# A change to a kernel

A Trainium2 kernel in Tile. Each change is traced through the code before it is run; then its result is given, and at the end why.

## The inputs

From the reference program:

~~~python
D_MODEL = 1024
BATCH = 1
SEQ = 256
DEPTH = 2
N_HEADS = 8
N_KV_HEADS = 2
HEAD_DIM = 64
Q_PER_KV = N_HEADS // N_KV_HEADS
ATTN_WIDTH = N_HEADS * HEAD_DIM
KV_WIDTH = N_KV_HEADS * HEAD_DIM
N_BRANCH = 3
CMP_LEN = 32
CMP_STRIDE = 16
CMP_HIDDEN = 128
SEL_LEN = 64
SEL_TOPK = 16
N_LOCAL_SEL = 2
WINDOW = 512
Q_BLOCK = 64
CONV_WIDTH = D_MODEL // 2
CONV_KERNEL = 31
MIX_WIDTH = ATTN_WIDTH + CONV_WIDTH
IN_WIDTH = ATTN_WIDTH + 6 * KV_WIDTH + N_HEADS * N_BRANCH + 2 * CONV_WIDTH
ROPE_THETA = 500000.0
ROPE_DIM = HEAD_DIM // 4
D_FF = 7 * D_MODEL // 2
N_EXPERTS = 8
TOP_K = 2
MOE_BLOCK = 128
EPS = 1e-6
kernel_name = "hybrid_nsa_conformer_moe"
_drawn_inputs = setup_inputs
def setup_inputs(seed: int = 0) -> dict:
    key = jax.random.key(seed)
    keys = list(jax.random.split(key, 32))
    def nrm(i, shape, scale):
        return scale * jax.random.normal(keys[i], shape, jnp.float32)
    n_dense = (DEPTH + 1) // 2
    n_moe = DEPTH // 2
    x = nrm(0, (BATCH, SEQ, D_MODEL), 1.0)
    offsets = jax.random.randint(keys[1], (BATCH, 1), 0, 2048, dtype=jnp.int32)
    positions = offsets + jnp.arange(SEQ, dtype=jnp.int32)[None, :]
    return {
        "x": x,
        "positions": positions,
        "attn_norm_g": 1.0 + nrm(2, (DEPTH, D_MODEL), 0.02),
        "ffn_norm_g": 1.0 + nrm(3, (DEPTH, D_MODEL), 0.02),
        "w_in": nrm(4, (DEPTH, D_MODEL, IN_WIDTH), D_MODEL ** -0.5),
        "w_out": nrm(5, (DEPTH, MIX_WIDTH, D_MODEL), MIX_WIDTH ** -0.5),
        "q_norm_g": 1.0 + nrm(6, (DEPTH, HEAD_DIM), 0.02),
        "k_norm_g": 1.0 + nrm(7, (DEPTH, N_BRANCH, HEAD_DIM), 0.02),
        "cmp_pos_k": nrm(8, (DEPTH, CMP_LEN, HEAD_DIM), 0.1),
        "cmp_w1_k": nrm(9, (DEPTH, CMP_LEN * HEAD_DIM, CMP_HIDDEN), (CMP_LEN * HEAD_DIM) ** -0.5),
        "cmp_w2_k": nrm(10, (DEPTH, CMP_HIDDEN, HEAD_DIM), CMP_HIDDEN ** -0.5),
        "cmp_pos_v": nrm(11, (DEPTH, CMP_LEN, HEAD_DIM), 0.1),
        "cmp_w1_v": nrm(12, (DEPTH, CMP_LEN * HEAD_DIM, CMP_HIDDEN), (CMP_LEN * HEAD_DIM) ** -0.5),
        "cmp_w2_v": nrm(13, (DEPTH, CMP_HIDDEN, HEAD_DIM), CMP_HIDDEN ** -0.5),
        "conv_w": nrm(14, (DEPTH, CONV_KERNEL, CONV_WIDTH), CONV_KERNEL ** -0.5),
        "conv_b": nrm(15, (DEPTH, CONV_WIDTH), 0.02),
        "conv_ln_g": 1.0 + nrm(16, (DEPTH, CONV_WIDTH), 0.02),
        "conv_ln_b": nrm(17, (DEPTH, CONV_WIDTH), 0.02),
        "ffn_w_gate": nrm(18, (n_dense, D_MODEL, D_FF), D_MODEL ** -0.5),
        "ffn_w_up": nrm(19, (n_dense, D_MODEL, D_FF), D_MODEL ** -0.5),
        "ffn_w_down": nrm(20, (n_dense, D_FF, D_MODEL), D_FF ** -0.5),
        "moe_router": nrm(21, (n_moe, D_MODEL, N_EXPERTS), D_MODEL ** -0.5),
        "moe_w_gate": nrm(22, (n_moe, N_EXPERTS, D_MODEL, D_FF), D_MODEL ** -0.5),
        "moe_w_up": nrm(23, (n_moe, N_EXPERTS, D_MODEL, D_FF), D_MODEL ** -0.5),
        "moe_w_down": nrm(24, (n_moe, N_EXPERTS, D_FF, D_MODEL), D_FF ** -0.5),
    }
def setup_inputs(seed=0):
    import zlib
    import numpy as np
    out = dict(_drawn_inputs(seed))
    spreads = {}
    factors = {'q_norm_g': 5.735, 'k_norm_g': 4.23, 'cmp_pos_k': 7.492, 'conv_ln_b': 3.154}
    for name, (base, spread) in spreads.items():
        noise = np.random.default_rng([zlib.crc32(name.encode()), seed]).standard_normal(out[name].shape)
        drawn = base * np.exp(spread * noise) if base else spread * noise
        out[name] = jnp.asarray(drawn.astype(out[name].dtype))
    for name, factor in factors.items():
        out[name] = (out[name] * factor).astype(out[name].dtype)
    return out
~~~

## The kernel

This version passes the check below. Parts that the changes do not touch are left out, as marked.

~~~python
import math
from contextlib import ExitStack
import numpy as np
import concourse.bass as bass
import concourse.tile as tile
from concourse import mybir
from concourse.bass import ds
from concourse._compat import with_exitstack
F32 = mybir.dt.float32
F32R = mybir.dt.float32r
I32 = mybir.dt.int32
BF16 = mybir.dt.bfloat16
# ... lines 13 to 16 left out
P = 128
D = 1024
S = 256
NB = 2
DK = 8
HEADS = 8
KV = 2
G = 4
HD = 64
NCMP = 15
CMP_LEN = 32
CONV_K = 31
FF = 3584
NE = 8
# ... lines 31 to 33 left out
INV_FREQ = (np.float32(500000.0) ** (np.float32(-2.0) * np.arange(8, dtype=np.float32)
                                     / np.float32(16.0))).astype(np.float32)
TWO_PI_HI = 6.28125
TWO_PI_MID = 1.93500518798828125e-3
TWO_PI_LO = 3.0199159819e-7
MAGIC = 12582912.0
TINY = 1.1754943508222875e-38
# ... lines 41 to 53 stand in the diff
def trunk(ctx: ExitStack, tc: tile.TileContext, x, positions, attn_norm_g, ffn_norm_g, w_in, w_out,
          q_norm_g, k_norm_g, cmp_pos_k, cmp_w1_k, cmp_w2_k, cmp_pos_v, cmp_w1_v, cmp_w2_v,
          conv_w, conv_b, conv_ln_g, conv_ln_b, ffn_w_gate, ffn_w_up, ffn_w_down,
          moe_router, moe_w_gate, moe_w_up, moe_w_down, out):
    nc = tc.nc
    DEPTH = w_in.shape[0]
    const = ctx.enter_context(tc.tile_pool(name="const", bufs=1))
    par = ctx.enter_context(tc.tile_pool(name="par", bufs=1))
    rawp = ctx.enter_context(tc.tile_pool(name="rawp", bufs=RAW))
    wp = ctx.enter_context(tc.tile_pool(name="wp", bufs=WB))
    keep = ctx.enter_context(tc.tile_pool(name="keep", bufs=1))
    act2 = ctx.enter_context(tc.tile_pool(name="act2", bufs=2))
    nsm = ctx.enter_context(tc.tile_pool(name="nsm", bufs=2))
# ... lines 67 to 73 left out
    def bank_b(name="mb"):
        return pb.tile([P, 512], F32, name=name, tag="mb")
    def acc_bank(name="acc"):
        return pacc.tile([P, 2, 512], F32, name=name, tag="acc")
    def w_rows(w, k0, nk, c0, ncol):
        return w[k0 * P:(k0 + nk) * P, c0:c0 + ncol].rearrange("(k p) c -> p k c", p=P)
    def in_items(layer):
        w = w_in[layer]
        its = [(w_rows(w, 0, DK, 512, 256), DK, 256)]
        def conv_in(pair):
# ... lines 84 to 90 stand in the diff
        for w in (wg, wu):
            its += [(w_rows(w, kk * 4, 4, fc * 512, 512), 4, 512) for kk in range(2)]
        return its
    def down_items(wd, fc):
        return [(w_rows(wd, fc * 4 + kk * 2, 2, 0, D), 2, D) for kk in range(2)]
    items = []
    for layer in range(DEPTH):
# ... lines 98 to 104 left out
        for ws in sets:
# ... lines 106 to 111 left out
    class Stream:
        def __init__(self):
            self.raws, self.parts, self.loaded, self.split = {}, [], 0, 0
        def load(self, upto):
            while self.loaded < min(upto, len(items)):
                src, na, nn = items[self.loaded]
# ... lines 118 to 121 left out
        def convert(self, upto):
            while self.split < min(upto, 2 * len(items)):
                ri, half = divmod(self.split, 2)
                if half == 0:
                    self.load(ri + RAW)
                _, na, nn = items[ri]
                per = na // 2
                r = self.raws[ri][:, half * per:(half + 1) * per]
                h = wp.tile([P, per, nn], F32R, name="wh", tag="wh")
                lo = wp.tile([P, per, nn], F32R, name="wl", tag="wl")
# ... lines 132 to 137 left out
        def take(self, ahead=WB):
            if not self.parts:
                self.convert(self.split + 1)
            g, h, lo = self.parts.pop(0)
            self.convert(g + ahead)
            return h, lo
        def more(self, n=1):
            self.convert(self.split + n)
        def take_group(self, n):
            return [self.take(WB - j) for j in range(n)]
    stream = Stream()
    side = []
    def run_side(n=1):
        for _ in range(min(n, len(side))):
# ... lines 152 to 184 left out
    ident = const.tile([P, P], F32, name="ident")
    nc.vector.tensor_scalar(ident, jp, 0.0, None, op0=ALU.is_equal)
# ... lines 187 to 195 left out
        nc.vector.tensor_tensor(lo, src, hi.bitcast(F32), op=ALU.subtract)
    def mm3(dst, ah, al, bh, bl, start, stop, skip=False):
        nc.tensor.matmul(dst, ah, bh, start=start, stop=False, skip_group_check=skip)
        nc.tensor.matmul(dst, ah, bl, start=False, stop=False, skip_group_check=skip)
        nc.tensor.matmul(dst, al, bh, start=False, stop=stop, skip_group_check=skip)
# ... lines 201 to 209 left out
    class Norm:
# ... lines 211 to 215 left out
        def scale(self, b):
# ... lines 217 to 225 left out
        def turn(self, b, banks):
            t = self.xn[b] = nsm.tile([P, D], F32, name="xn")
            for n in range(2):
                ns = slice(n * 512, (n + 1) * 512)
                nc.vector.scalar_tensor_tensor(t[:, ns], xt[:, b, ns], self.rs[:, b:b + 1], self.g[:, ns],
                                               op0=ALU.mult, op1=ALU.mult)
            for n in range(2):
                ks, bs = slice(n * 4, n * 4 + 4), slice(b * P, (b + 1) * P)
                transpose_split(t[:, n * 512:(n + 1) * 512], self.hi[:, ks, bs], self.lo[:, ks, bs],
                                banks[n])
    crow, posr, wgt, w2, kg, qg, cw, cw5, posT, wgH, wgL = ({} for _ in range(11))
    later = {}
# ... lines 238 to 264 left out
    def setup_rope():
# ... lines 266 to 268 left out
        def rope_table(n, cols, posi, name):
# ... lines 270 to 284 left out
            cs = const.tile([n, cols, 2, 8], F32, name=name + "cs")
# ... lines 286 to 293 left out
    def setup_masks():
        cmask = const.tile([P, 2, P], F32, name="cmask")
        nc.vector.memset(cmask[:, 0], 0.0)
        nc.vector.tensor_scalar(cmask[:, 1], upper, BIG, None, op0=ALU.mult)
        swapm = const.tile([P, P], F32, name="swapm")
        nc.vector.tensor_tensor(swapm, jp, jp, op=ALU.mult)
        nc.vector.tensor_scalar(swapm, swapm, 4096.0, None, op0=ALU.is_equal)
        cmpm = const.tile([P, NB, 16], F32, name="cmpm")
        nc.vector.tensor_scalar(cmpm, cend, 0.0, BIG, op0=ALU.is_gt, op1=ALU.mult)
# ... lines 303 to 305 left out
        hm = const.tile([P, HEADS], F32, name="hm")
        hm2 = const.tile([P, HEADS], F32, name="hm2")
        nc.vector.tensor_scalar(hm, hq, 0.0, None, op0=ALU.is_ge)
        nc.vector.tensor_scalar(hm2, hq, 16.0, None, op0=ALU.is_lt)
        nc.vector.tensor_tensor(hm, hm, hm2, op=ALU.mult)
        nc.vector.tensor_scalar(ltm, ltm, 0.0, None, op0=ALU.is_gt)
        later.update(cmask=cmask, swapm=swapm, cmpm=cmpm, cvalid=cvalid, hm=hm)
    def setup_q(layer):
        nc.vector.tensor_scalar(qg[layer], qg[layer], -0.125, None, op0=ALU.mult)
    def setup_layer(layer):
        n = str(layer)
        cw[layer] = par.tile([P, 4, 34], F32, name="cw" + n, tag="cw")
        cw5[layer] = par.tile([P, 4, 34], F32, name="cw5" + n, tag="cw5")
# ... lines 319 to 322 left out
        nc.vector.tensor_scalar(cw5[layer], cw[layer], 0.5, None, op0=ALU.mult)
        wgH[layer] = par.tile([P, DK, 24], F32R, name="wgH" + n, tag="wgH")
        wgL[layer] = par.tile([P, DK, 24], F32R, name="wgL" + n, tag="wgL")
# ... lines 326 to 331 left out
        for half in range(2):
            r = slice(half * 64, half * 64 + 64)
            nc.vector.tensor_copy(posT[layer][r], pp[r, :, half * 16:half * 16 + 16])
    def rope(sm, v, cs, sn):
# ... lines 336 to 344 left out
        nc.vector.tensor_tensor(v[:, :, :16], t1, t2, op=ALU.add)
    pending = None
    for layer in range(DEPTH):
        phase = ExitStack()
        act = phase.enter_context(tc.tile_pool(name="attn", bufs=1))
        sm = phase.enter_context(tc.tile_pool(name="attn_sm", bufs=2))
        def t2k(shape, name, dtype=F32):
            return sm.tile(shape, dtype, name=name, tag="t2k", bufs=T2)
        if layer == 0:
            load_params(0, t2k, nc.gpsimd)
        hT, hTL = act_pair("hT")
# ... lines 356 to 361 stand in the diff
        stream.more()
        nrm.turn(0, (bank_a, bank_a))
        if layer:
            nrm.scale(1)
        stream.more()
        pq = [bank_b("pq") for _ in range(NB)]
        ws = []
        for k in range(DK):
            ws.append(stream.take(0))
            if k == 3:
                stream.more()
                nrm.turn(1, (bank_a, bank_a))
                stream.more()
# ... lines 375 to 380 stand in the diff
        cos_c, sin_c = later["cmp"]
        qT = act.tile([P, HEADS, S], F32R, name="qT", tag="qT")
        qss = [sm.tile([P, HEADS], F32, name="qss") for _ in range(NB)]
        qn, qst = {}, {}
        def q_square(b):
            sq = t2k([P, HEADS, HD], "qsq")
            nc.scalar.activation(sq.rearrange("p h d -> p (h d)"), pq[b], AF.Square)
            nc.vector.tensor_reduce(qss[b], sq, AX.X, ALU.add)
            rsqrt_mean(qss[b], qss[b], HD)
        def q_rope(b):
            qn[b] = t2k([P, HEADS, HD], "qn")
            nc.vector.tensor_tensor(qn[b], pq[b].rearrange("p (h d) -> p h d", h=HEADS),
                                    qg[layer][:, None, :].to_broadcast([P, HEADS, HD]), op=ALU.mult)
            rope(sm, qn[b], cos_t[:, b], sin_t[:, b])
        def q_split(b):
            for half in range(2):
                hs = slice(half * G, half * G + G)
                v = qn[b][:, hs]
                nc.vector.tensor_tensor(v, v, qss[b][:, hs, None].to_broadcast([P, G, HD]), op=ALU.mult)
                t = qst[b, half] = t2k([P, G, 2, HD], "qst", F32R)
                nc.scalar.copy(t[:, :, 0], v)
            for half in range(2):
                t = qst[b, half]
                nc.vector.tensor_tensor(t[:, :, 1], qn[b][:, half * G:half * G + G], t[:, :, 0].bitcast(F32),
                                        op=ALU.subtract)
        def q_turn(b, half):
            pt = bank_b("pqT").rearrange("p (g t) -> p g t", g=G)
            src = qst[b, half].bitcast(F32)
# ... lines 409 to 424 stand in the diff
        cvg = nsm.tile([P, D], F32, name="cvg", tag="xn").rearrange("p (c t) -> p c t", c=4)
        def glu(pair, pu):
            for c in range(2):
                th = t2k([P, S], "th")
# ... lines 429 to 449 stand in the diff
            nd = NDT[pair]
# ... lines 451 to 499 stand in the diff
        def k_square(b):
            sq = t2k([P, 2, P], "ksq")
            nc.scalar.activation(sq, pkh[b][:, :, 0].rearrange("p s h d -> p s (h d)"), AF.Square)
            nc.vector.tensor_reduce(kss[b], sq.rearrange("p s (h d) -> p (s h) d", h=KV), AX.X, ALU.add)
            rsqrt_mean(kss[b], kss[b], HD)
        def k_rope(b):
            kn = kns[b] = t2k([P, 4, HD], "kn")
            nc.vector.tensor_tensor(kn.rearrange("p (s h) d -> p s h d", s=2), pkh[b][:, :, 0],
                                    kg[layer][:, 1:3, None, :].to_broadcast([P, 2, KV, HD]), op=ALU.mult)
            nc.scalar.copy(v_sb[:, b], pkh[b][:, :, 1].rearrange("p s h d -> p s (h d)"))
            rope(sm, kn, cos_t[:, b], sin_t[:, b])
        def k_split(b):
            kn = kns[b]
            nc.vector.tensor_tensor(kn, kn, kss[b][:, :, None].to_broadcast([P, 4, HD]), op=ALU.mult)
            kn = kn[:, :, None, :].to_broadcast([P, 4, 2, HD])
            t = kst[b] = [t2k([P, 4, 2, HD], "kst", F32R) for _ in range(2)]
            nc.scalar.copy(t[0], kn)
            nc.vector.tensor_tensor(t[1], kn, t[0].bitcast(F32), op=ALU.subtract)
        def k_turn(b, part):
            pt = bank_a("pkT").rearrange("p (a t) -> p a t", a=4)
            src = kst[b][part].bitcast(F32)
# ... lines 521 to 528 stand in the diff
        st = {}
        steps = [(0, h, 2) for h in range(0, HEADS, 2)] + [(1, h, 1) for h in range(HEADS)]
        def scores(i):
            b, h0, hs = steps[i]
            nk = (b + 1) * P
            pss = bank_a("pss").rearrange("p (h s k) -> p h s k", h=hs, s=2)
            sc2 = t2k([P, 512], "sc2").rearrange("p (h s k) -> p h s k", h=hs, s=2)
            nm = sm.tile([P, hs, 2], F32, name="nm", bufs=4)
            for j in range(hs):
                h = h0 + j
                for part in range(2):
                    nc.tensor.matmul(pss[:, j], qT[:, h, b * P:(b + 1) * P], kT[:, part, :, h // G, :nk],
                                     start=(part == 0), stop=(part == 1))
# ... lines 542 to 596 stand in the diff
        kcT = act.tile([P, KV, 2, 16], F32R, name="kcT")
        vblk = act.tile([P, HEADS, HD], F32, name="vblk")
        cmp_t = {}
        def cmp_hidden(q):
            if q == 0:
                cmp_t["ph"] = bank_b("ph").rearrange("p (i n) -> p i n", i=2)
            i = q // 2
            for li in range(q % 2 * 8, q % 2 * 8 + 8):
                nc.tensor.matmul(cmp_t["ph"][:, i, :31], w1[i][:, li], blk[:, i, li, :31],
                                 start=(li == 0), stop=(li == 15))
        def cmp_gelu():
            ph = cmp_t["ph"]
# ... lines 609 to 624 left out
        def cmp_heads():
# ... lines 626 to 631 left out
            nc.tensor.matmul(pv[:, :HD], hr.rearrange("p k g n -> p (k g n)"), w2[layer][:, 1], start=True, stop=True)
            kc = sm.tile([16, KV, HD], F32, name="kc", bufs=1)
            nc.gpsimd.memset(kc, 0.0)
            nc.vector.tensor_scalar(kc[:NCMP], pkc[:NCMP, :P].rearrange("p (h d) -> p h d", h=KV), 0.5, None,
                                    op0=ALU.mult)
            sq = sm.tile([NCMP, KV, HD], F32, name="kcsq", tag="kcd", bufs=1)
            nc.vector.tensor_tensor(sq, kc[:NCMP], kc[:NCMP], op=ALU.mult)
            ss = sm.tile([NCMP, KV], F32, name="kcss")
            nc.vector.tensor_reduce(ss, sq, AX.X, ALU.add)
            rsqrt_mean(ss, ss, HD)
# ... lines 642 to 648 stand in the diff
            nc.vector.tensor_tensor(kc, kc, ss[:, :, None].to_broadcast([NCMP, KV, HD]), op=ALU.mult)
            nc.vector.tensor_tensor(kc, kc, kg[layer][:NCMP, 0][:, None, :].to_broadcast([NCMP, KV, HD]),
                                    op=ALU.mult)
            rope(sm, kc, cos_c[:, 0], sin_c[:, 0])
            kcd = cmp_t["kcd"] = sm.tile([16, KV, 2, HD], F32, name="kcd", bufs=1)
            nc.vector.tensor_copy(kcd, cmp_t["kc"][:, :, None, :].to_broadcast([16, KV, 2, HD]))
        def cmp_keys():
            pt = bank_b("pkc")[:, :32].rearrange("p (k n) -> p k n", k=KV)
            for kv in range(KV):
                nc.tensor.transpose(pt[:, kv], cmp_t["kcd"][:, kv].rearrange("p c d -> p (c d)"),
# ... lines 659 to 665 stand in the diff
            for c in range(4):
                nc.tensor.transpose(ptp[:, c], pr[:, c * P:(c + 1) * P], ident)
            prT = t2k([P, 4, P], "prT")
            nc.scalar.copy(prT, ptp)
            st[i] = prT
        def values(i):
            b, h0, hs = steps[i]
            if h0 == 0:
                pos[b] = acc_bank("po")
            prT = st.pop(i).rearrange("p (h s c) t -> p h s c t", h=hs, s=2)
            for j in range(hs):
                h = h0 + j
                kv = h // G
                for s in range(2):
                    for c in range(b + 1):
                        nc.tensor.matmul(pos[b][:, s, h * HD:(h + 1) * HD], prT[:, j, s, c],
                                         v_sb[:, c, s, kv * HD:(kv + 1) * HD], start=(c == 0), stop=(c == b))
        cst = {}
        def cmp_scores(b):
            psc = bank_b("psc")[:, :2 * P].rearrange("p (h a n) -> p h a n", h=HEADS, a=2)
# ... lines 686 to 692 stand in the diff
            nc.vector.tensor_tensor(sc, sc, mn[:, :, None].to_broadcast([P, HEADS, 16]), op=ALU.subtract)
            pcm = sm.tile([P, HEADS, 16], F32, name="pcmp")
            nc.scalar.activation(pcm, sc, AF.Exp, scale=-1.0)
            cst[b] = pcm
        def cmp_probs(b):
            pcm = cst[b]
            ptc = bank_b("ptc")
            nc.tensor.transpose(ptc[:, :P], pcm.rearrange("p h n -> p (h n)"), ident)
            pcT = sm.tile([P, P], F32, name="pcT")
            nc.scalar.copy(pcT, ptc[:, :P])
            nc.vector.tensor_reduce(rsum[b][:, :, 0], pcm, AX.X, ALU.add)
            cfc = sm.tile([P, HEADS], F32, name="cfc")
            nc.vector.tensor_scalar(cfc, rsum[b][:, :, 0], TINY, None, op0=ALU.max)
            nc.vector.reciprocal(cfc, cfc)
            nc.vector.tensor_tensor(cfc, cfc, gates[b][:, :, 0], op=ALU.mult)
            cst[b] = pcT, cfc
        def cmp_values(b):
            pcT, cfc = cst.pop(b)
            poc = bank_b("poc")
            nc.tensor.matmul(poc, pcT, vblk.rearrange("p h d -> p (h d)"), start=True, stop=True)
            o2 = t2k([P, HEADS, HD], "o2")
            nc.vector.tensor_tensor(o2, poc.rearrange("p (h d) -> p h d", h=HEADS),
                                    cfc[:, :, None].to_broadcast([P, HEADS, HD]), op=ALU.mult)
            nc.vector.tensor_tensor(ob[b], ob[b], o2, op=ALU.add)
        def join(b):
            cf = sm.tile([P, HEADS, 2], F32, name="cf")
            nc.vector.tensor_scalar(cf, rsum[b][:, :, 1:], TINY, None, op0=ALU.max)
            nc.vector.reciprocal(cf, cf)
            nc.vector.tensor_tensor(cf, cf, gates[b][:, :, 1:], op=ALU.mult)
            for s in range(2):
                o = t2k([P, HEADS, HD], "o2") if s else ob[b]
                nc.vector.tensor_tensor(o, pos[b][:, s].rearrange("p (h d) -> p h d", h=HEADS),
                                        cf[:, :, s:s + 1].to_broadcast([P, HEADS, HD]), op=ALU.mult)
                if s:
                    nc.vector.tensor_tensor(ob[b], ob[b], o, op=ALU.add)
        def turn(b):
# ... lines 729 to 739 stand in the diff
            nc.scalar.activation(mean, pm[:, :S], AF.Copy, scale=1.0 / 512)
            sqv = act.tile([P, 4, S], F32, name="sqv", tag="a4")
            for c in range(0, 4, 2):
                nc.vector.tensor_tensor(cv[:, c:c + 2], cv[:, c:c + 2], mean[:, None, :].to_broadcast([P, 2, S]),
                                        op=ALU.subtract)
                nc.scalar.activation(sqv[:, c:c + 2], cv[:, c:c + 2], AF.Square)
            ln["sq"] = sqv
        def ln_var():
            pv = bank_b("pvar")
            for b in range(NB):
                for c in range(4):
                    nc.tensor.matmul(pv[:, b:b + 1], ln["sq"][:, c, b * P:(b + 1) * P], ones[:, 0:1],
                                     start=(c == 0), stop=(c == 3))
            rv = sm.tile([P, NB], F32, name="rv")
            rsqrt_mean(rv, pv[:, :NB], 512)
            ln["rv"] = rv
        def ln_scale():
            pr = bank_b("prs")
            for b in range(NB):
                nc.tensor.matmul(pr[:, b * P:(b + 1) * P], ln["rv"][:, b:b + 1].to_broadcast([P, P]), ident,
# ... lines 760 to 814 stand in the diff
                nc.vector.tensor_tensor(xt[:, b], xt[:, b], pout[b].rearrange("p n d -> p (n d)"), op=ALU.add)
            manual.close()
            break
        phase = ctx.enter_context(ExitStack())
        act = phase.enter_context(tc.tile_pool(name="mixer", bufs=1))
        mx2 = phase.enter_context(tc.tile_pool(name="mixer2", bufs=2))
        sm = phase.enter_context(tc.tile_pool(name="mixer_sm", bufs=2))
        hT, hTL = act_pair("hF")
        i = layer // 2
        hid = {}
        if layer % 2 == 0:
# ... lines 826 to 836 left out
            def params_in():
                setup_q(layer + 1)
                setup_layer(layer + 1)
                later["rtH"] = par.tile([P, DK, NE], F32R, name="rtH")
                later["rtL"] = par.tile([P, DK, NE], F32R, name="rtL")
                evac_split(later["rtH"], later["rtL"], rt)
            def ffn_in(fc, beside=None):
                banks = []
                for bank in (bank_a, bank_b):
                    pbk = [bank("pgu").rearrange("p (i t) -> p i t", i=2) for _ in range(2)]
                    for k in range(DK):
                        if beside and bank is bank_a and k in (3, 5):
                            beside(k // 2 - 1)
                        wh, wl = stream.take()
# ... lines 851 to 863 left out
            def ffn_first():
                pg = [bank_a("pgt") for _ in range(NB)]
                ws = []
# ... lines 867 to 878 left out
                pu = [bank_b("put") for _ in range(NB)]
                for k in range(DK):
                    w = stream.take()
                    for b in range(NB):
                        token_mm(pu[b], w, b, k)
                        if k < 1:
                            sgs.append(sm.tile([P, 512], F32, name="sgt", tag="sg"))
# ... lines 886 to 893 left out
            def ffn_out(fc):
# ... lines 895 to 906 left out
                else:
                    ws = stream.take_group(4)
# ... lines 909 to 947 left out
        for b in range(NB):
            other = lg[:, b][:, None, :].to_broadcast([P, NE, NE])
            own = lg[:, b][:, :, None].to_broadcast([P, NE, NE])
            gt = sm.tile([P, NE, NE], F32, name="gt")
# ... lines 952 to 963 left out
        slot = act.tile([P, NB, NE], F32, name="slot")
        nc.vector.scalar_tensor_tensor(slot.rearrange("p b e -> p (b e)"), ppos[:, :2 * NE], 1.0,
                                       sel.rearrange("p b e -> p (b e)"), op0=ALU.add, op1=ALU.mult)
        nc.vector.tensor_scalar(slot, slot, 1.0, None, op0=ALU.subtract)
# ... lines 968 to 996 left out
        def gate_values():
# ... lines 998 to 1002 left out
            gs = sm.tile([P, NB], F32, name="gs")
# ... lines 1004 to 1025 left out
            ovr = sm.tile([P, NE, NE], F32, name="gt")
# ... lines 1027 to 1041 left out
        def moe_in(e, fc):
            xg, xgL = xgs[e]
            pgu = []
            for bank in (bank_a, bank_b):
                pg = bank("pg")
                for k in range(DK):
                    wh, wl = stream.take()
# ... lines 1049 to 1179 left out
def kernel(**inputs):
# ... lines 1181 to 1187 left out
    for name in _INS:
        a = _np.ascontiguousarray(inputs[name])
        arrays[f"in_{name}_dram"] = a
        args.append(nc.dram_tensor(f"in_{name}_dram", a.shape, _mybir.dt.from_np(a.dtype), kind="ExternalInput").ap())
    for i, (shape, dtype) in enumerate(_OUTS):
        dt = _mybir.dt.from_np(_np.dtype(dtype))
        args.append(nc.dram_tensor(f"out_{i}_dram", shape, dt, kind="ExternalOutput").ap())
# ... lines 1195 to 1198 left out
~~~

## The check

Each version is built for the chip and then run in the instruction-level simulator with its race detector on. The run must end, and the outputs must be finite and agree with the reference within bounds. A version can fail by a data race, a semaphore race, a deadlock, NaN or inf, wrong values, a read of memory that it has not written, or a refusal by the build. The simulator fills memory that was never written with NaN and refuses most reads of bytes that still belong to an earlier tile. Tile gives a tile its slot at its first write; tiles of one tag take their slots in the order in which the code first writes them, while other ready work may be reordered; a deadlock over slots is found when the kernel is built. The race detector takes semaphore waits and drains, with what follows from them, as order. Queue order serves between TensorE's matmuls and transposes, except in the row-tile case below; on another engine it does not order a compute instruction's write after an earlier compute instruction's read, whatever the distance. It also counts as data races, when nothing orders them, two engines on one PSUM bank and 32-partition quadrant, reads included; two matmuls from different row tiles of one tiling mode into one bank and quadrant; and two Pool instructions in which different Q7 cores both read or both write the same 16 partitions, the cores being counted from each operand's start partition. A wait on an engine's compute instruction covers its earlier compute instructions. Most reads of SBUF or PSUM bytes last written under another tensor's name are refused, padding included.

## Change 1, to the kernel above

~~~diff
--- before.py
+++ after.py
@@ -41,13 +41,21 @@
 STOP = None
 RAW = 7
 WB = 4
-NDT = (13, 20)
+NDT = (20, 20)
+ORDER = ("kv", "uA", "gt", "uB", "kvc")
+GAP = 12
+POS = dict(qs0=0, qs1=1, qr0=1, qx0=3, qt00=5, qt01=6, qr1=4, qx1=6, qt10=8, qt11=9, ks0=8, ks1=8, kr0=9, kx0=11,
+           kr1=12, kx1=14, kt00=15, kt01=16, kt10=18, kt11=19, gtan=32, gate=33, kvo=55, swap=56, blk0=56, blk1=56,
+           ph0=57, ph1=58, ph2=59, ph3=60, gelu=61, heads=62, cnorm=63, keys=64, lmerge=58, lmean=59, lvar=61,
+           lscale=63, lout=65, cs0=65, cs1=65, cp0=66, cp1=67, cv0=68, cv1=69, join0=38, join1=57, turn0=70, turn1=74)
+POS.update({f"S{i}": 20 + 3 * i for i in range(12)})
+POS.update({f"P{i}": 24 + 3 * i for i in range(12)})
+POS.update({f"V{i}": 26 + 3 * i for i in range(12)})
+TV = [0] * 24 + [2] * 32 + [2] * 28
+TG = [0] * 24 + [1] * 32 + [1] * 28
+FLUSH = 57
+SETUP = (13, 14)
 T2 = 8
-TV = [1] * 8 + [0, 0, 0, 0, 1, 0, 0, 1, 0, 0] + [1] * 6 + [4] * 8
-TG = [1, 2] * 4 + [1] * 16 + [3] * 8
-QPOS = [0, 1, 2, 5, 11, 12, 7, 13, 17, 18]
-KPOS = [0, 1, 2, 3, 8, 9, 11, 12, 14, 15]
-BPOS = [4, 5, 6, 7, 8, 8, 9, 10, 11, 9, 10, 11]
 def sub_ap(t, offset, ap):
     return bass.AP(tensor=t.tensor, offset=t.offset + offset, ap=ap)
 @with_exitstack
@@ -84,7 +92,10 @@
             return [(w_rows(w, 0, DK, 1304 + part * 512 + pair * 256, 256), DK, 256) for part in range(2)]
         def rows(c0):
             return [(w_rows(w, kk * 4, 4, c0, 512), 4, 512) for kk in range(2)]
-        its = rows(0) + conv_in(0) + rows(768) + conv_in(1) + its
+        parts = {"kv": rows(768), "uA": conv_in(0), "uB": conv_in(1), "kvc": its, "gt": []}
+        its = rows(0)
+        for name in ORDER:
+            its += parts[name]
         return its + [(w_rows(w_out[layer], kk * 2, 2, 0, D), 2, D) for kk in (2, 3, 0, 1)]
     def mix_items(wg, wu, wd, fc):
         its = []
@@ -356,6 +367,8 @@
         nrm = Norm(gb if layer else gb0, hT, hTL, pending)
         def token_mm(dst, w, b, k):
             mm3(dst, hT[:, k, b * P:(b + 1) * P], hTL[:, k, b * P:(b + 1) * P], w[0], w[1], k == 0, k == DK - 1)
+        def setup_first():
+            setup_layer(0)
         nrm.scale(0)
         if layer == 0:
             nrm.scale(1)
@@ -375,6 +388,7 @@
             token_mm(pq[0], ws[k], 0, k)
         if layer == 0:
             setup_rope()
+            setup_q(0)
         for k in range(DK):
             token_mm(pq[1], ws[k], 1, k)
         cos_t, sin_t = later["tok"]
@@ -409,16 +423,19 @@
             for g in range(G):
                 nc.tensor.transpose(pt[:, g], src[:, g].rearrange("p a d -> p (a d)"), ident)
             nc.scalar.copy(qT[:, half * G:half * G + G, b * P:(b + 1) * P], pt)
-        def conv_proj(between):
-            pu = acc_bank("pu").rearrange("p c (i t) -> p c i t", i=2)
-            for part in range(2):
-                for k in range(DK):
-                    wh, wl = stream.take()
-                    for c in range(2):
-                        mm3(pu[:, c, part], wh[:, c * P:(c + 1) * P], wl[:, c * P:(c + 1) * P],
-                            hT[:, k], hTL[:, k], part == 0 and k == 0, part == 1 and k == DK - 1, skip=True)
-                    between(part * DK + k)
-            return pu
+        pus = {}
+        def conv_proj(pair, n):
+            part, k = divmod(n, DK)
+            if n == 0:
+                pus[pair] = acc_bank("pu").rearrange("p c (i t) -> p c i t", i=2)
+            pu = pus[pair]
+            wh, wl = stream.take()
+            for c in range(2):
+                mm3(pu[:, c, part], wh[:, c * P:(c + 1) * P], wl[:, c * P:(c + 1) * P],
+                    hT[:, k], hTL[:, k], part == 0 and k == 0, part == 1 and k == DK - 1, skip=True)
+            if n == 2 * DK - 1:
+                glu(pair, pu)
+        ready = set()
         hpad = act.tile([P, 4, S + CONV_K - 1], F32, name="hpad")
         nc.gpsimd.memset(hpad[:, :, :CONV_K - 1], 0.0)
         cv = nsm.tile([P, D], F32, name="cv", tag="xn").rearrange("p (c t) -> p c t", c=4)
@@ -429,21 +446,22 @@
                 nc.scalar.activation(th, pu[:, c, 1], AF.Tanh, scale=0.5)
                 nc.vector.scalar_tensor_tensor(hpad[:, 2 * pair + c, CONV_K - 1:], th, 1.0, pu[:, c, 0],
                                                op0=ALU.add, op1=ALU.mult)
+            ready.add(pair)
         def tap_v(c, j):
             src = hpad[:, c, j:j + S]
             if j == 0:
-                nc.vector.tensor_scalar(cv[:, c], src, cw5l[:, c, 0:1], cwl[:, c, 31:32],
+                nc.vector.tensor_scalar(cv[:, c], src, cw5[layer][:, c, 0:1], cw[layer][:, c, 31:32],
                                         op0=ALU.mult, op1=ALU.add)
             else:
-                nc.vector.scalar_tensor_tensor(cv[:, c], src, cw5l[:, c, j:j + 1], cv[:, c],
+                nc.vector.scalar_tensor_tensor(cv[:, c], src, cw5[layer][:, c, j:j + 1], cv[:, c],
                                                op0=ALU.mult, op1=ALU.add)
         def tap_g(c, j, first):
             src = hpad[:, c, j:j + S]
             if first:
-                nc.scalar.activation(cvg[:, c], src, AF.Copy, scale=cw5l[:, c, j:j + 1])
+                nc.scalar.activation(cvg[:, c], src, AF.Copy, scale=cw5[layer][:, c, j:j + 1])
             else:
                 tap = sm.tile([P, S], F32, name="tap", bufs=3)
-                nc.scalar.activation(tap, src, AF.Copy, scale=cw5l[:, c, j:j + 1])
+                nc.scalar.activation(tap, src, AF.Copy, scale=cw5[layer][:, c, j:j + 1])
                 nc.gpsimd.tensor_tensor(cvg[:, c], cvg[:, c], tap, op=ALU.add)
         vs, gs = [], []
         for pair in range(2):
@@ -451,49 +469,22 @@
             vs.append([lambda c=c, j=j: tap_v(c, j) for j in range(nd) for c in (2 * pair, 2 * pair + 1)])
             gs.append([lambda c=c, j=j, nd=nd: tap_g(c, j, j == nd) for j in range(nd, CONV_K)
                        for c in (2 * pair, 2 * pair + 1)])
-        slots = [0]
-        ready = [0]
-        def taps(more=0):
-            k = slots[0]
-            slots[0] += 1
-            for units, n in ((vs, TV[k] + more), (gs, TG[k] + more)):
-                for _ in range(n):
-                    for u in units[:ready[0]]:
-                        if u:
-                            u.pop(0)()
-                            break
-        q_list = [lambda: q_square(0), lambda: q_square(1), lambda: q_rope(0), lambda: q_split(0),
-                  lambda: q_turn(0, 0), lambda: q_turn(0, 1), lambda: q_rope(1), lambda: q_split(1),
-                  lambda: q_turn(1, 0), lambda: q_turn(1, 1)]
-        def at(lst, positions, n):
-            for f, p in zip(lst, positions):
-                if p == n:
-                    f()
-        def beside_a(n):
-            if layer == 0 and n == 0:
-                setup_q(0)
-            at(q_list, QPOS, n)
-            if layer == 0 and n == 10:
-                setup_layer(0)
-        pu = conv_proj(beside_a)
-        cwl, cw5l = cw[layer], cw5[layer]
-        glu(0, pu)
-        ready[0] = 1
+        def some(lst, n):
+            for _ in range(n):
+                for pair in sorted(ready):
+                    if lst[pair]:
+                        lst[pair].pop(0)()
+                        break
         w1 = load_w1(layer)
         load_w2(layer)
         gf = bcast_row("gf", ffn_norm_g, layer * D, D, nc.sync, tag="g")
-        if layer == 0:
-            setup_masks()
-        cmask, cmpm, hm = later["cmask"], later["cmpm"], later["hm"]
         pk = [bank_a("pkk") for _ in range(NB)]
-        for k in range(DK):
+        pkh = [t.rearrange("p (s t h d) -> p s t h d", s=2, t=2, h=KV) for t in pk]
+        def kv_proj(k):
             w = stream.take()
             for b in range(NB):
                 token_mm(pk[b], w, b, k)
-            at(q_list, QPOS, 16 + k)
-            taps()
         kss = [sm.tile([P, 4], F32, name="kss") for _ in range(NB)]
-        pkh = [t.rearrange("p (s t h d) -> p s t h d", s=2, t=2, h=KV) for t in pk]
         kT = act.tile([P, 2, 2, KV, S], F32R, name="kT")
         v_sb = act.tile([P, NB, 2, P], F32, name="v_sb")
         kns, kst = {}, {}
@@ -521,8 +512,6 @@
             for a in range(4):
                 nc.tensor.transpose(pt[:, a], src[:, a].rearrange("p c d -> p (c d)"), ident)
             nc.scalar.copy(kT[:, part, :, :, b * P:(b + 1) * P].rearrange("p s h t -> p (s h) t"), pt)
-        k_square(0)
-        k_square(1)
         rsum = [sm.tile([P, HEADS, 3], F32, name="rsum") for _ in range(NB)]
         ob = [t2k([P, HEADS, HD], "o") for _ in range(NB)]
         pos = {}
@@ -542,55 +531,49 @@
             for j in range(hs):
                 for s in range(2):
                     nc.vector.tensor_tensor_reduce(
-                        sc2[:, j, s], pss[:, j, s], cmask.rearrange("p a k -> p (a k)")[:, S - nk:],
+                        sc2[:, j, s], pss[:, j, s], later["cmask"].rearrange("p a k -> p (a k)")[:, S - nk:],
                         1.0, HUGE, ALU.add, ALU.min, nm[:, j, s:s + 1])
                     nc.scalar.activation(sc2[:, j, s], sc2[:, j, s], AF.Exp, bias=nm[:, j, s:s + 1],
                                          scale=-1.0, accum_out=rsum[b][:, h0 + j, 1 + s:2 + s])
             st[i] = sc2.rearrange("p h s k -> p (h s k)")
-        k_list = [lambda: k_rope(0), lambda: k_split(0), lambda: k_rope(1), lambda: k_split(1),
-                  lambda: k_turn(0, 0), lambda: k_turn(0, 1), lambda: k_turn(1, 0), lambda: k_turn(1, 1),
-                  lambda: scores(0), lambda: scores(1)]
-        def beside_b(n):
-            at(k_list, KPOS, n)
-            taps()
-        pu = conv_proj(beside_b)
-        glu(1, pu)
-        ready[0] = 2
         kvg = {}
-        def kv_gate_proj(k):
+        def cmp_proj(k):
             if k == 0:
                 kvg["p"] = acc_bank("pkv").rearrange("p a (i t) -> p a i t", i=2)
-            p = kvg["p"]
             wh, wl = stream.take()
             for i in range(2):
                 cs_ = slice(i * P, (i + 1) * P)
-                mm3(p[:, 0, i], wh[:, cs_], wl[:, cs_], hT[:, k], hTL[:, k], k == 0 and i == 0, k == DK - 1,
+                mm3(kvg["p"][:, 0, i], wh[:, cs_], wl[:, cs_], hT[:, k], hTL[:, k], k == 0 and i == 0, k == DK - 1,
                     skip=True)
-            mm3(p[:24, 1, 0], wgH[layer][:, k], wgL[layer][:, k], hT[:, k], hTL[:, k], k == 0, k == DK - 1)
+        def gate_proj(k):
+            if k == 0:
+                kvg["g"] = bank_b("pg")
+            mm3(kvg["g"][:24, :S], wgH[layer][:, k], wgL[layer][:, k], hT[:, k], hTL[:, k], k == 0, k == DK - 1)
         blk = act.tile([P, 2, 16, 32], F32, name="blk", tag="a4")
         gate = act.tile([P, NB, 24], F32, name="gate")
-        def kv_gate_out():
-            p = kvg["p"]
-            gT = kvg["gT"] = sm.tile([24, S], F32, name="gT", tag="row", bufs=1)
+        gates = [gate[:, b].rearrange("p (h r) -> p h r", r=3) for b in range(NB)]
+        def cmp_proj_out():
             kvc = kvg["kvc"] = t2k([P, 2, S], "kvc")
-            nc.scalar.copy(kvc, p[:, 0])
-            nc.scalar.activation(gT, p[:24, 1, 0], AF.Tanh, scale=0.5)
-        def kv_swap():
-            nc.tensor.matmul(kvg["p"][:, 0], later["swapm"], kvg["kvc"], start=True, stop=True)
-            pgt = kvg["p"][:, 1]
-            for b in range(NB):
-                nc.tensor.transpose(pgt[:, b, :24], kvg["gT"][:, b * P:(b + 1) * P], ident[:24, :24])
+            nc.scalar.copy(kvc, kvg["p"][:, 0])
+        def cmp_swap():
+            nc.tensor.matmul(kvg["p"][:, 1], later["swapm"], kvg["kvc"], start=True, stop=True)
         def blk_part(i):
             for kv in range(KV):
                 for half in range(2):
-                    src = kvg["kvc"] if kv == half else kvg["p"][:, 0]
+                    src = kvg["kvc"] if kv == half else kvg["p"][:, 1]
                     r = slice(half * 64, half * 64 + 64)
                     nc.vector.tensor_copy(
                         blk[r, i, :, kv * NCMP:(kv + 1) * NCMP],
                         src[r, i, 16 * half:16 * half + 240].rearrange("p (n l) -> p l n", l=16))
             nc.vector.tensor_copy(blk[:, i, :, 30], posT[layer][:, i])
+        def gate_tanh():
+            gT = kvg["gT"] = sm.tile([24, S], F32, name="gT", tag="row", bufs=1)
+            nc.scalar.activation(gT, kvg["g"][:24, :S], AF.Tanh, scale=0.5)
         def gates_out():
-            nc.vector.tensor_scalar(gate, kvg["p"][:, 1, :, :24], 1.0, 0.5, op0=ALU.add, op1=ALU.mult)
+            pgt = bank_b("pgt").rearrange("p (b n) -> p b n", b=2)
+            for b in range(NB):
+                nc.tensor.transpose(pgt[:, b, :24], kvg["gT"][:, b * P:(b + 1) * P], ident[:24, :24])
+            nc.vector.tensor_scalar(gate, pgt[:, :, :24], 1.0, 0.5, op0=ALU.add, op1=ALU.mult)
             for b in range(NB):
                 gc = gate[:, b].rearrange("p (h r) -> p h r", r=3)[:, :, 0]
                 nc.vector.tensor_scalar(gc, gc, later["cvalid"][:, b:b + 1], None, op0=ALU.mult)
@@ -642,7 +625,7 @@
             vr = sm.tile([P, HD], F32, name="vr", tag="hx", bufs=1)
             nc.vector.tensor_scalar(vr, pv[:, :HD], 0.5, None, op0=ALU.mult)
             nc.vector.tensor_tensor(vblk, vr[:, None, :].to_broadcast([P, HEADS, HD]),
-                                    hm[:, :, None].to_broadcast([P, HEADS, HD]), op=ALU.mult)
+                                    later["hm"][:, :, None].to_broadcast([P, HEADS, HD]), op=ALU.mult)
             cmp_t.update(kc=kc, ss=ss)
         def cmp_norm():
             kc, ss = cmp_t["kc"][:NCMP], cmp_t["ss"]
@@ -659,7 +642,6 @@
                                     ident[:16, :16])
             evac_split(kcT[:, :, 0], kcT[:, :, 1], pt)
         mix, mixL = act_pair("mix")
-        gates = [gate[:, b].rearrange("p (h r) -> p h r", r=3) for b in range(NB)]
         def probs(i):
             pr = st[i]
             ptp = bank_b("ptp").rearrange("p (c t) -> p c t", c=4)
@@ -686,7 +668,7 @@
             for h in range(HEADS):
                 nc.tensor.matmul(psc[:, h], qT[:, h, b * P:(b + 1) * P], kcT[:, h // G], start=True, stop=True)
             sc = sm.tile([P, HEADS, 16], F32, name="scmp")
-            nc.vector.tensor_tensor(sc, psc[:, :, 0], cmpm[:, b][:, None, :].to_broadcast([P, HEADS, 16]), op=ALU.add)
+            nc.vector.tensor_tensor(sc, psc[:, :, 0], later["cmpm"][:, b][:, None, :].to_broadcast([P, HEADS, 16]), op=ALU.add)
             nc.vector.tensor_tensor(sc, psc[:, :, 1], sc, op=ALU.add)
             mn = sm.tile([P, HEADS], F32, name="mncmp")
             nc.vector.tensor_reduce(mn, sc, AX.X, ALU.min)
@@ -729,11 +711,12 @@
             bs = slice(b * P, (b + 1) * P)
             transpose_split(ob[b].rearrange("p h d -> p (h d)"), mix[:, 0:4, bs], mixL[:, 0:4, bs], bank_b)
         ln = {}
-        def ln_mean():
-            pm = bank_b("pmean")
+        def ln_merge():
             for c in range(0, 4, 2):
                 if NDT[c // 2] < CONV_K:
                     nc.vector.tensor_tensor(cv[:, c:c + 2], cv[:, c:c + 2], cvg[:, c:c + 2], op=ALU.add)
+        def ln_mean():
+            pm = bank_b("pmean")
             for c in range(4):
                 nc.tensor.matmul(pm[:, :S], ones, cv[:, c], start=(c == 0), stop=(c == 3))
             mean = sm.tile([P, S], F32, name="mean", tag="row", bufs=1)
@@ -760,55 +743,74 @@
                                  start=True, stop=True)
             sqv = ln["sq"]
             for c in range(4):
-                nc.vector.scalar_tensor_tensor(cv[:, c], cv[:, c], cw5l[:, c, 32:33], pr[:, :S],
+                nc.vector.scalar_tensor_tensor(cv[:, c], cv[:, c], cw5[layer][:, c, 32:33], pr[:, :S],
                                                op0=ALU.mult, op1=ALU.mult)
-                nc.scalar.activation(sqv[:, c], cv[:, c], AF.Tanh, bias=cw5l[:, c, 33:34])
+                nc.scalar.activation(sqv[:, c], cv[:, c], AF.Tanh, bias=cw5[layer][:, c, 33:34])
+        def ln_out():
+            sqv = ln["sq"]
             for c in range(4):
-                nc.vector.tensor_scalar(cv[:, c], cv[:, c], cw5l[:, c, 33:34], None, op0=ALU.add)
+                nc.vector.tensor_scalar(cv[:, c], cv[:, c], cw5[layer][:, c, 33:34], None, op0=ALU.add)
                 nc.vector.scalar_tensor_tensor(cv[:, c], sqv[:, c], 1.0, cv[:, c], op0=ALU.add, op1=ALU.mult)
                 evac_split(mix[:, 4 + c], mixL[:, 4 + c], cv[:, c])
-        n = len(steps)
-        def after_proj():
-            kv_swap()
-            gates_out()
-            blk_part(0)
-            blk_part(1)
-        b_list = [after_proj] + [lambda q=q: cmp_hidden(q) for q in range(4)] + [
-            cmp_gelu, cmp_heads, cmp_norm, cmp_keys, ln_mean, ln_var, ln_scale]
-        for i in range(n + 1):
-            if i:
-                values(i - 1)
-            if i < n:
-                probs(i)
-            if i + 2 < n:
-                scores(i + 2)
-            if i < 4:
-                kv_gate_proj(2 * i)
-                kv_gate_proj(2 * i + 1)
-                if i == 3:
-                    kv_gate_out()
-            at(b_list, BPOS, i)
-            if i in (5, 12):
-                join(i // 10)
-            if i < 8:
-                taps(0 if i < 7 else 4 * CONV_K)
         pout = [acc_bank("pout") for _ in range(NB)]
         def out_mm(w, kf, b):
             for n in range(2):
                 ns = slice(n * 512, (n + 1) * 512)
                 mm3(pout[b][:, n], mix[:, kf, b * P:(b + 1) * P], mixL[:, kf, b * P:(b + 1) * P],
                     w[0][:, ns], w[1][:, ns], kf == 4, kf == 3)
-        ends = [[lambda: cmp_scores(0), lambda: cmp_scores(1)], [lambda: cmp_probs(0), lambda: cmp_probs(1)],
-                [lambda: cmp_values(0), lambda: cmp_values(1)], [lambda: turn(0), lambda: turn(1)]]
-        for k in range(4):
-            w = stream.take()
-            for b in range(NB):
-                out_mm(w, 4 + k, b)
-                ends[k][b]()
-        ws = stream.take_group(4)
+        dense = []
+        for name in ORDER:
+            dense += {"kv": [lambda k=k: kv_proj(k) for k in range(DK)],
+                      "uA": [lambda k=k: conv_proj(0, k) for k in range(2 * DK)],
+                      "uB": [lambda k=k: conv_proj(1, k) for k in range(2 * DK)],
+                      "kvc": [lambda k=k: cmp_proj(k) for k in range(DK)],
+                      "gt": [lambda k=k: gate_proj(k) for k in range(DK)]}[name]
+        dense += [lambda: None] * GAP
+        ws = []
+        def out_conv(k, b):
+            if b == 0:
+                ws.append(stream.take())
+            out_mm(ws[k], 4 + k, b)
+        def out_attn(k, b):
+            if b == 0 and k == 0:
+                ws.extend(stream.take_group(4))
+            out_mm(ws[4 + k], k, b)
+        dense += [lambda k=k, b=b: out_conv(k, b) for k in range(4) for b in range(NB)]
+        dense += [lambda k=k, b=b: out_attn(k, b) for b in range(NB) for k in range(4)]
+        events = []
         for b in range(NB):
-            for k in range(4):
-                out_mm(ws[k], k, b)
+            events += [(f"qs{b}", lambda b=b: q_square(b))]
+        for b in range(NB):
+            events += [(f"qr{b}", lambda b=b: q_rope(b)), (f"qx{b}", lambda b=b: q_split(b)),
+                       (f"qt{b}0", lambda b=b: q_turn(b, 0)), (f"qt{b}1", lambda b=b: q_turn(b, 1))]
+        events += [(f"ks{b}", lambda b=b: k_square(b)) for b in range(NB)]
+        for b in range(NB):
+            events += [(f"kr{b}", lambda b=b: k_rope(b)), (f"kx{b}", lambda b=b: k_split(b)),
+                       (f"kt{b}0", lambda b=b: k_turn(b, 0)), (f"kt{b}1", lambda b=b: k_turn(b, 1))]
+        events += [("gtan", gate_tanh), ("gate", gates_out)]
+        for i in range(len(steps)):
+            events += [(f"S{i}", lambda i=i: scores(i)), (f"P{i}", lambda i=i: probs(i)),
+                       (f"V{i}", lambda i=i: values(i))]
+            if i == 3:
+                events += [("join0", lambda: join(0))]
+        events += [("kvo", cmp_proj_out), ("swap", cmp_swap), ("join1", lambda: join(1))]
+        events += [(f"blk{i}", lambda i=i: blk_part(i)) for i in range(2)]
+        events += [(f"ph{q}", lambda q=q: cmp_hidden(q)) for q in range(4)]
+        events += [("gelu", cmp_gelu), ("heads", cmp_heads), ("cnorm", cmp_norm), ("keys", cmp_keys)]
+        events += [("lmerge", ln_merge), ("lmean", ln_mean), ("lvar", ln_var), ("lscale", ln_scale), ("lout", ln_out)]
+        for b in range(NB):
+            events += [(f"cs{b}", lambda b=b: cmp_scores(b)), (f"cp{b}", lambda b=b: cmp_probs(b)),
+                       (f"cv{b}", lambda b=b: cmp_values(b)), (f"turn{b}", lambda b=b: turn(b))]
+        for slot in range(len(dense)):
+            dense[slot]()
+            if layer == 0 and slot in SETUP:
+                (setup_first, setup_masks)[SETUP.index(slot)]()
+            for name, f in events:
+                if POS[name] == slot:
+                    f()
+            more = 4 * CONV_K if slot == FLUSH else 0
+            some(vs, TV[slot] + more)
+            some(gs, TG[slot] + more)
         phase.close()
         if STOP == ("attn", layer):
             for b in range(NB):
~~~

### Trace

1. The hunks in diff order.
 - Constants: `NDT` becomes (20, 20). `ORDER`, `GAP`, `POS`, `FLUSH`, `SETUP` and new `TV`/`TG` replace the three position lists.
 - `in_items`: weight items follow `ORDER`.
 - `setup_first` is added, and `setup_q(0)` moves beside `setup_rope()`.
 - `conv_proj(pair, n)` does one k step per call; its `acc` tile is kept in `pus`.
 - Taps read `cw5[layer]`; `ready` becomes a set.
 - `kv_proj(k)` fills the two `pkk` banks.
 - Masks are read through `later[...]`.
 - `cmp_proj` keeps an `acc` tile and `gate_proj` gets its own `mb` bank. The swap goes to `kvg["p"][:, 1]`, and the gate transposes go to a new `pgt`.
 - `gates` moves up; `ln_merge` and `ln_out` are split off.
 - The final loop runs `dense` slots and fires `events` by `POS`.

2. Slot numbering. kv has 8 calls (0 to 7), uA 16 (8 to 23), gt 8 (24 to 31), uB 16 (32 to 47), kvc 8 (48 to 55), GAP 12 (56 to 67), out_conv 8 (68 to 75) and out_attn 8 (76 to 83). The total is 84. `TV` has 24 + 32 + 28 = 84 entries and so does `TG`, so indexing stays inside.

3. Does the weight stream match the takes? Items run rows(0), rows(768), conv_in(0), conv_in(1), the 256-column item, then w_out. Takes run 8 for pq, 8 for kv, 16 for uA, none for gt, 16 for uB, 8 for kvc, then 4 + 4. `parts["kvc"]` takes `its` before it is rebound. The shapes agree: 512 columns for kv, 256 for uA. Matched.

4. Setup before use. Slot 13 runs `setup_layer(0)` and slot 14 runs `setup_masks()`. The first reader of wgH is `gate_proj(0)` at 24. Taps can start at 24, since `TV[23]` is 0. cmask is first read by S0 at 20, cvalid by `gates_out` at 33, swapm at 56. `setup_q(0)` is traced before `q_rope(0)` at slot 1. For layer 1, `params_in` makes the same tables during the FFN. Each writer precedes its readers.

5. The q and k chain. qs0 0, qr0 1, qx0 3, qt 5 and 6; qs1 1, qr1 4, qx1 6, qt 8 and 9. The pq pair in `mb` is last read at slot 4, and the next `mb` tile comes at 5. pkk is complete after slot 7; ks is at 8, kr0 9, kr1 12, and `bank_a` is next asked for at 13 in layer 0, by `setup_layer(0)`, and at 15 in layer 1. kT for b = 0 is done at 16 and for b = 1 at 19; S0 is at 20. In order.

6. Is there a slot cycle on `acc`? The tiles are first written as pu0 at 8, po0 at V0 = 26, pu1 at 32, po1 at V4 = 38, pkv at 48, pout at 68. With two slots (the pool line is left out, but pout holds two at once), po1 needs po0 released by `join(0)`. join0 is at 38 too, and it is appended to `events` after i = 3 and before i = 4, so it comes ahead of V4. pu1 ends with `glu` at 47, before pkv at 48. pkv ends at blk1 = 56. No cycle.

7. Is there a cycle on tag `a4`, with one buffer? blk is written at 56 and read by ph0 to ph3 at 57 to 60. sqv is first written in `ln_mean` at 59, before ph3 is traced at 60. The Square waits for ph3. ph3 needs only w1, blk and the ph bank, none of which waits on sqv. ln_var, sqv's first TensorE reader, is at 61. TensorE's work up to ph3 may go ahead, so this waits but does not close a ring.

8. Gate path. `pg` in `mb` is held from 24 to gtan = 32, leaving the other `mb` slot for ptp at 24, 27 and 30. pgt is taken at 33 and read over `:24` for all 128 partitions, which two transposes have written. The reader is VectorE, which may read PSUM. gT (tag `row`, one buffer) is last read at 33, and mean comes at 59. Clean.

9. Swap. `cmp_proj` writes `p[:, 0, i]`; `cmp_swap` writes all 512 columns of `p[:, 1]` with start=True from kvc, copied at 55. blk_part at 56 reads kvc and `p[:, 1]`. In `events`, swap comes before blk. Written first.

10. Taps. Pair 0 has 20 × 2 = 40 V units, at two per slot from 24 done by 43. Pair 1 becomes ready at 47; the flush at 57 adds 124 to the count, emptying both lists. Each G list has 11 × 2 = 22. lmerge at 58 follows the flush, and lout at 65 precedes out_conv at 68.

11. Scores, probs and values by hand. S(i) = 20 + 3i, P(i) = 24 + 3i, V(i) = 26 + 3i. For b = 0 the steps are 0 to 3, with V3 at 35 and join0 at 38: all eight heads are written before the join. For b = 1 the steps are 4 to 11, one head each. V4 is at 38 (head 0), V7 at 47 (head 3), V10 at 56 (head 6), V11 at 59 (head 7). `join1=57`.

12. Does join(1) need head 7? It reads `pos[b][:, s].rearrange("p (h d) -> p h d", h=HEADS)`, all 512 columns of both banks. `values(11)` is the only writer of `pos[1][:, s, 448:512]`, through `h * HD:(h + 1) * HD` with h = 7. Slot 57 traces P11 and then join1; V11 is traced two slots later. Could reordering rescue it? Dependencies follow traced order: the later matmul becomes a write after join's read, so it waits for the join. In the old loop `values(i - 1)` with i = 12 ran before `join(1)`.

13. What do those bytes hold at the join? The tile po1 has received heads 0 to 6 only, columns 0 to 447. Columns 448 to 511 were last written under po0 or whichever earlier `acc` tile had the slot, and never under po1. The full-width VectorE read therefore takes in another tile's bytes in both banks. rsum for head 7 is there, since S11 is at 53, so only po1 is short.

14. Remaining tail: keys 64, cs 65, cp 66 and 67, cv 68 and 69, turn 70 and 74, out_attn from 76. cs uses kcT after keys; turn(1) follows cmp_values(1). These orders hold.

15. Weighing. The slot cycles in steps 6 and 7 do not close. The read in steps 11 to 13 is fixed by traced order in layer 0 and occurs on every schedule. It should be refused as a read of bytes belonging to an earlier tile, before the resulting wrong head 7 can reach an output comparison.

Verdict before the run: it reads memory that it has not written, or goes out of bounds (chance of passing: 3 in 100).

### Result

The version read memory that it had not written, or went out of bounds.

~~~text
RuntimeError: Attempt to read data for psum tensor po_1016 (id: 37) accessed memory that's potentially conflicting with
  - po_779 (line 85, id: 26)
~~~

## Trying a fix

Steps 11 to 13 found it. `po_1016` is po1, read whole by `join(1)` at slot 57; `po_779` is po0, whose bytes remain in head 7's columns until V11 at slot 59. The repair must trace join1 after V11; only its `POS` entry is wrong.

~~~diff
--- before.py
+++ after.py
@@ -48,5 +48,5 @@
            kr1=12, kx1=14, kt00=15, kt01=16, kt10=18, kt11=19, gtan=32, gate=33, kvo=55, swap=56, blk0=56, blk1=56,
            ph0=57, ph1=58, ph2=59, ph3=60, gelu=61, heads=62, cnorm=63, keys=64, lmerge=58, lmean=59, lvar=61,
-           lscale=63, lout=65, cs0=65, cs1=65, cp0=66, cp1=67, cv0=68, cv1=69, join0=38, join1=57, turn0=70, turn1=74)
+           lscale=63, lout=65, cs0=65, cs1=65, cp0=66, cp1=67, cv0=68, cv1=69, join0=38, join1=59, turn0=70, turn1=74)
 POS.update({f"S{i}": 20 + 3 * i for i in range(12)})
 POS.update({f"P{i}": 24 + 3 * i for i in range(12)})
~~~

At slot 59 `events` fires V11 before join1, so all 512 columns of both banks are written under po1. The join still precedes cv1 at 69 and pout at 68, which needs the released `acc` slot. No printed call takes a `t2k` tile between slots 57 and 59, so that tag's order stays. The remaining risk is a later fault that the stopped run hid, in the tail or in layer 1. Chance of passing: 88 in 100.

The patched version passed the check.

The run confirms that tracing `join(1)` behind `values(11)` clears the refusal and that no later fault shows in either layer; the patched version was not run on a chip. The patch cures the fault, since head 7 is now summed before it is read. It gives up only the planned place of join1, two slots earlier. `join0=38` needs no mending, as V3 is at 35.

## Why change 1 failed

The deciding rule is that most reads of bytes last written under another tile's name are refused; it comes from the check's text. Dependencies follow traced order, so a read issued too early is never held for its missing writer. Before the change, `values(i - 1)` stood ahead of the join in the loop body and protected it.

A chip would be harmed as well: by the code, the part of head 7's attention that `pos[1]` holds for the second token block would be formed from stale PSUM data, and its real sum would arrive after the read.

The trace in hindsight. The forecast before the first run was right, and by the real cause: steps 11 to 13 decided it. The message confirms step 13's guess that po0 or another earlier `acc` tile held the bytes.

Step 4 is false where it says "`params_in` makes the same tables". It calls `setup_q` and `setup_layer` and adds the router split; the masks are made once by `setup_masks` in layer 0 and kept in `later`.

Step 3's match of takes to parts rests on left-out lines of `Stream`, steps 6 and 8 on left-out pool sizes. The patched version, which changes only `join1`, settles that the slot cycles of steps 6 and 7 and the weight order do not fail the check.

To carry over. When a fixed loop is replaced by a table of slots, compute the slot of the last writer of each accumulated tile and compare it with the slot of the full-width read; here V11 at 59 against join1 at 57.
